# A change to a kernel

A Trainium2 kernel in raw Bass. Each change is traced through the code before it is run; then its result is given, and at the end why.

## The inputs

From the reference program:

~~~python
D_MODEL = 1024
BATCH = 1
SEQ = 256
DEPTH = 2
D_MIX = 2 * D_MODEL
SSD_WIDTH = D_MIX // 2
SSD_HEAD_DIM = 64
SSD_HEADS = SSD_WIDTH // SSD_HEAD_DIM
SSD_GROUPS = 2
SSD_STATE = 64
SSD_CONV = 4
SSD_CHUNK = 128
D_XBC = SSD_WIDTH + 2 * SSD_GROUPS * SSD_STATE
D_SSD_IN = SSD_WIDTH + D_XBC + SSD_HEADS
MLSTM_WIDTH = D_MIX // 4
MLSTM_HEAD_DIM = 128
MLSTM_HEADS = MLSTM_WIDTH // MLSTM_HEAD_DIM
MLSTM_CONV = 4
MLSTM_CHUNK = 128
D_MLSTM_IN = 2 * MLSTM_WIDTH + 2 * MLSTM_HEADS
RWKV_WIDTH = D_MIX // 4
RWKV_HEAD_DIM = 64
RWKV_HEADS = RWKV_WIDTH // RWKV_HEAD_DIM
RWKV_DECAY_RANK = 64
RWKV_AAA_RANK = 64
RWKV_GATE_RANK = 128
D_RWKV_IN = 3 * RWKV_WIDTH + RWKV_DECAY_RANK + RWKV_AAA_RANK + RWKV_GATE_RANK
D_IN = D_SSD_IN + D_MLSTM_IN + D_RWKV_IN
D_FF = 2816
FFN_HALF = 0.5
EPS = 1e-6
RWKV_GN_EPS = 64e-5
_first_inputs = first_inputs
_narrow_inputs = first_inputs
DEPTH_2 = 1
ATTN_WIDTH = D_MODEL // 2
CONV_WIDTH = D_MODEL - ATTN_WIDTH
HEAD_DIM = 64
CONV_K = 3
def setup_inputs(seed=0):
    out = dict(first_inputs(seed))
    for name, value in second_inputs(seed + 1).items():
        if name != "x":
            out[name + "_2"] = value
    return out
def setup_inputs(seed=0):
    import zlib
    import numpy as np
    out = dict(_drawn_inputs(seed))
    spreads = {}
    factors = {}
    for name, (base, spread) in spreads.items():
        noise = np.random.default_rng([zlib.crc32(name.encode()), seed]).standard_normal(out[name].shape)
        drawn = base * np.exp(spread * noise) if base else spread * noise
        out[name] = jnp.asarray(drawn.astype(out[name].dtype))
    for name, factor in factors.items():
        out[name] = (out[name] * factor).astype(out[name].dtype)
    return out
~~~

## The kernel

This version passes the check below. Parts that the changes do not touch are left out, as marked.

~~~python
from contextlib import ExitStack
import numpy as np
import concourse.bass as bass
from concourse import mybir
F32 = mybir.dt.float32
I32 = mybir.dt.int32
F32R = mybir.dt.float32r
ALU = mybir.AluOpType
ACT = mybir.ActivationFunctionType
AX = mybir.AxisListType
T = 256
D = 1024
# ... lines 13 to 24 left out
def columns(spec):
    at, out = 0, {}
# ... lines 27 to 36 left out
LC, LN = columns(LAYER_SPEC)
# ... lines 38 to 46 left out
CC, CN = columns(CONST_SPEC)
def in_parts(name, what):
    return name != "w_ada_2" and not (name == "w_in" and what[1] >= EARLY)
def blocks():
# ... lines 51 to 62 left out
    out.extend(("w_in_2", 0, ("two", n)) for n in range(12))
    out.extend(("w_out_2", 0, ("two", n)) for n in range(4))
    ffn("w_up_2", "w_down_2", 0)
# ... lines 66 to 72 stand in the diff
        self.sem, self.n, self.at = sem, 0, {}
    def up(self, *event):
        self.n += 1
        if event:
            self.at[event] = self.n
        return self.sem, 1
    def on(self, *event):
        return self.sem, self.at[event] if Signal.known else 1
    def last(self):
        return self.sem, self.n
    def clear(self):
        self.n, self.at = 0, {}
class Blank:
    def wait_ge(self, sem, n):
        return self
    def then_inc(self, sem, n):
        return self
    def matmul(self, *a, **k):
        return self
    def transpose(self, *a, **k):
        return self
    def activation(self, *a, **k):
        return self
    def tensor_tensor(self, *a, **k):
        return self
    def tensor_scalar(self, *a, **k):
        return self
    def scalar_tensor_tensor(self, *a, **k):
        return self
# ... lines 102 to 109 left out
    def memset(self, *a, **k):
        return self
# ... lines 112 to 115 left out
        self.do, self.passed = engine, {}
    def wait_ge(self, sem, n):
        if n > self.passed.get(id(sem), 0):
            self.passed[id(sem)] = n
            self.do.wait_ge(sem, n)
def in_turns(steps, turns, needs):
# ... lines 122 to 131 stand in the diff
        assert len(out) > before, done
# ... lines 133 to 151 stand in the diff
            return done["rwkv"] == steps["rwkv"]
        if s == "fin" and k == 0:
# ... lines 154 to 163 stand in the diff
                return all(done[n] == steps[n] for n in [*lanes, "scan", "proj", "ssd"])
            if k == 4:
                return done["fin"] == steps["fin"]
        return True
    return in_turns(steps, turns, needs)
def second_order_of(steps):
    attends = [f"att{j}" for j in range(4)]
    turns = ["proj", "conv", *attends, "norm1", "norm0", "first"]
    def needs(s, k, done):
        if s == "conv":
            return done["proj"] >= 2 * (20 + k) + 2
        if s in attends:
            return done["proj"] >= 24
        if s == "norm1" and k == 0:
            return done["conv"] == steps["conv"]
        if s == "norm0" and k == 0:
            return all(done[n] == steps[n] for n in attends)
        if s == "first":
# ... lines 182 to 184 left out
def hybrid_kernel(nc, xin, wst, lp, sp2, cst, out):
    ctx = ExitStack()
    with ctx:
        def sb(name, shape, dt=F32):
# ... lines 189 to 198 left out
        p_pe, p_act, p_dve, p_pool = sig("p_pe"), sig("p_act"), sig("p_dve"), sig("p_pool")
        s_pe, s_act, s_dve, s_pool = sig("s_pe"), sig("s_act"), sig("s_dve"), sig("s_pool")
        r_pe, r_act, r_dve, r_pool = sig("r_pe"), sig("r_act"), sig("r_dve"), sig("r_pool")
        l_pe, l_act, l_dve = ([sig(f"l_{n}{j}") for j in range(4)] for n in ("pe", "act", "dve"))
        d_pe, d_act, d_dve, d_pool = sig("d_pe"), sig("d_act"), sig("d_dve"), sig("d_pool")
# ... lines 204 to 211 left out
        bank = [ctx.enter_context(nc.psum_tensor(f"bank{i}", [128, 512], F32)) for i in range(8)]
# ... lines 213 to 217 left out
        C = sb("C", [128, CC["gs"]])
# ... lines 219 to 221 left out
        TT2 = sb("TT2", [128, 3, T])
# ... lines 223 to 227 left out
        with ExitStack() as part_a:
# ... lines 229 to 236 left out
            MS = sa("MS", [128, 2192])
# ... lines 238 to 244 left out
            XC = sa("XC", [128, 12, T])
            RW = sa("RW", [128, 8 * T])
            Y = sa("Y", [128, 16, T])
        with ExitStack() as part_d:
# ... lines 249 to 252 left out
            XEr, BIGr, _, XMr, _, XCr = (sr(n, list(q.shape)) for n, q in (
# ... lines 254 to 275 left out
        ident = C[:, CC["id"]:CC["id"] + 128]
# ... lines 277 to 280 left out
        m0 = C[:, CC["m0"]:CC["m0"] + 128]
        def lpc(name, i=0, p=slice(0, 128)):
            return LP[p, LC[name] + i:LC[name] + i + 1]
# ... lines 284 to 291 left out
        turn = {i: q for q, i in enumerate(splits)}
# ... lines 293 to 338 left out
            return p_pool.on("ada", what[1] // 12, what[1] % 12 + 8) if name == "w_ada_2" else p_pe.on("tile", l, 2 * what[1] + 1)
# ... lines 340 to 365 left out
        def dve_rsqrt(e, signal, src, n, scale, bias, at, event, floor=False):
# ... lines 367 to 450 left out
        def pe_ffn(e, f):
            gu, dn, l = ffn_names(f)
            for j in range(NF):
# ... lines 454 to 463 left out
                for h in range(2):
                    for k in range(KT):
                        if j + h == 0:
                            e.wait_ge(*x_low_on(f, k))
                        at = k * 256 + h * 128
# ... lines 469 to 482 left out
            for n in range(KT):
# ... lines 484 to 487 left out
                for h in range(2):
                    q = turn_of(dn, l, ("rows", n, h))
                    e.wait_ge(*low_on(q))
                    for k in range(11):
# ... lines 492 to 494 left out
                        m = three(e, b[:, 0:T], q, slice(k * 128, k * 128 + 128), HH[:, kk, :], HL[:, kk, :], kk == 0, kk == NF - 1)
                    m.then_inc(*f_pe.up("dn", f, n, h))
        def act_hidden(e, f, j):
            e.wait_ge(*f_dve.on("h", f, j))
            e.do.activation(HH[:, j, :], HT[:, j % 3, :], ACT.Copy).then_inc(*f_act.up("hh", f, j))
        def act_ffn(e, f):
# ... lines 501 to 506 stand in the diff
                if f == 4:
                    if j >= 2:
                        e.wait_ge(*f_dve.on("conv", j - 2))
# ... lines 510 to 513 left out
                    e.do.activation(FP[:, 2 * (j % 2):2 * (j % 2) + 2, 2:T + 2], b[:, :].rearrange("p (a t) -> p a t", a=2),
                                    ACT.Copy).then_inc(*f_act.up())
                    if j >= 2:
                        e.wait_ge(*f_dve.on("h", f, j - 2))
                    e.do.activation(FA[:, j % 2, :], b[:, T:2 * T], ACT.Identity, scale=spc("fw", 110 + j), bias=spc("fb", 22 + j)).then_inc(*f_act.up())
                    if j >= 3:
                        e.wait_ge(*f_pool.on("hl", f, j - 3))
                    e.do.activation(HT[:, j % 3, :], b[:, 0:T], ACT.Identity, scale=spc("fw", 88 + j), bias=spc("fb", j)).then_inc(*f_act.up("taken", f, j))
# ... lines 522 to 571 left out
        def dve_conv(e, j):
            q = FP[:, 2 * (j % 2):2 * (j % 2) + 2, :]
            e.wait_ge(*f_act.on("taken", 4, j))
            for d, ch, a, event in ((FA[:, j % 2, :], 22 + j, 1, "conv_g"), (HT[:, j % 3, :], j, 0, "conv")):
                e.do.scalar_tensor_tensor(d, q[:, a, 0:T], spc("fw", ch), d, ALU.mult, ALU.add).then_inc(*f_dve.up())
                e.wait_ge(*f_dve.last())
                e.do.scalar_tensor_tensor(d, q[:, a, 1:T + 1], spc("fw", 44 + ch), d, ALU.mult, ALU.add).then_inc(*f_dve.up(event, j))
        def dve_ffn(e, f):
            gu, dn, l = ffn_names(f)
            if f == 4:
                e.wait_ge(*b_act.on("xnh2", 0))
                e.do.memset(FP[:, :, 0:2], 0.0).then_inc(*f_dve.up("pads"))
# ... lines 584 to 589 stand in the diff
                    continue
                if f < 4 and j == 1:
# ... lines 592 to 599 left out
            for n in range(KT):
                for h in range(2):
                    if h == 1:
# ... lines 603 to 609 left out
                        if f < 3:
                            e.wait_ge(*f_act.on("xnh", f, n))
                            e.do.scalar_tensor_tensor(XNL[:, n, :], X[:, n, :], lpc("n1" if f == 1 else "nm", n), XNH[:, n, :].bitcast(F32),
                                                   ALU.mult, ALU.subtract).then_inc(*f_dve.up("xnl", f, n))
# ... lines 614 to 651 left out
        p64 = slice(0, 64)
        rate, mst, scl, w0h, a0h, oka, mid, gf1, m2 = (KP[:, a:b] for a, b in (
            (0, 1), (1, 2), (2, 14), (14, 18), (18, 22), (22, 26), (26, 42), (42, 50), (50, 54)))
        def conved(ch):
            return XC[:, ch, :] if ch < 8 else BC[:, ch - 8, :] if ch < 10 else XC[:, ch - 2, :]
        def tile_bank(i):
            return bank[2 + i % 4] if i < 14 else bank[i % 2]
        def ada_at(i):
            return (i - 4) // 2 if i % 2 == 0 and i >= 20 else None
        def is_conv(i):
# ... lines 662 to 669 stand in the diff
            return i % 2 == 1 and i // 2 < EARLY - AHEAD
        def pe_proj(e, l):
            f = 2 * l
            for i in range(43):
                n, s, b = i // 2, i % 2, tile_bank(i)
                for half in range(2):
                    if i < 40 and half == 0:
                        if i < 4:
                            e.wait_ge(*f_dve.on("add", f, 2 + i))
                        elif i < 14:
                            e.wait_ge(*p_dve.on("first", l, i - 4))
                        elif i < 16:
                            e.wait_ge(*p_act.on("rstd", l))
                        else:
                            e.wait_ge(*p_act.on("first", l, i - 2))
                            if ada_at(i - 2) is not None:
                                e.wait_ge(*p_dve.on("ada", l, ada_at(i - 2)))
                        if n < EARLY:
                            e.wait_ge(*low_on(turn_of("w_in", l, ("two", n))))
                        else:
                            e.wait_ge(*landed(place["w_in", l, ("two", n)]))
                            e.wait_ge(*p_dve.on("normed", l, 4))
                    if i < 40:
                        for kt in range(4 * half, 4 * half + 4):
                            at = slice(kt * 256 + s * 128, kt * 256 + s * 128 + 128)
                            if n < EARLY:
                                if i == 0:
                                    e.wait_ge(*f_dve.on("xnl", f, kt))
                                m = three(e, b[:, 0:T], turn_of("w_in", l, ("two", n)), at, XNH[:, kt, :], XNL[:, kt, :], kt == 0, kt == KT - 1)
                            else:
                                wt = ring[:, place["w_in", l, ("two", n)] % NSLOT, :]
                                m = e.do.matmul(b[:, 0:T], wt[:, at], XN[:, kt, :], start=kt == 0, stop=kt == KT - 1)
                        if half:
                            m.then_inc(*p_pe.up("tile", l, i))
                    if half and i == 0:
                        e.wait_ge(*f_pool.on("sum", f, KT - 2))
# ... lines 706 to 712 stand in the diff
                    if half and ada_at(i) is not None:
                        n = ada_at(i)
                        if i >= 40:
                            e.wait_ge(*p_act.on("first", l, 38))
                            e.wait_ge(*p_dve.on("ada", l, n - 1))
                        e.wait_ge(*p_pool.on("ada", l, n))
                        for s in range(2):
                            m = e.do.matmul(bank[0][:, 256 + s:257 + s], AD[:, n % 2, 128 * s:128 * s + 128], ones[:, 0:1], start=True, stop=True)
                        m.then_inc(*p_pe.up("ada", l, n))
                    yield
        def act_proj(e, l):
            for i in range(43):
# ... lines 725 to 731 stand in the diff
                    e.wait_ge(*p_dve.on("second", l, i - 2))
                    e.do.activation(TT2[:, (i - 2) % 3, :], conved(channel(i - 2)), ACT.Tanh).then_inc(*p_act.up("third", l, i - 2))
                if is_conv(i) or is_gate(i):
                    e.wait_ge(*p_pe.on("tile", l, i))
                    if ada_at(i) is not None:
                        e.wait_ge(*p_pe.on("ada", l, ada_at(i)))
                if is_conv(i):
                    e.wait_ge(*p_dve.on("start", l))
                    if i >= 18:
# ... lines 741 to 749 stand in the diff
        def dve_first(e, l, i):
            e.wait_ge(*p_pe.on("tile", l, i))
            e.wait_ge(*p_act.on("rstd", l))
            e.do.tensor_tensor(UP[:, i % 3, 1:T + 1], tile_bank(i)[:, 0:T], ACC[:, :], ALU.mult).then_inc(*p_dve.up("first", l, i))
        def dve_second(e, l, i):
            if i < 14:
                o = us[:, i, :]
                e.wait_ge(*p_pool.on("sub", l, i))
                e.do.scalar_tensor_tensor(o, o, lpc("mu", i), UP[:, i % 3, 1:T + 1], ALU.mult, ALU.add).then_inc(*p_dve.up("second", l, i))
# ... lines 759 to 773 stand in the diff
                else:
                    e.do.tensor_scalar(Y[:, o, :], q, 0.5, 0.5, ALU.mult, ALU.add).then_inc(*p_dve.up("second", l, i))
        def dve_start(e, l):
            e.wait_ge(*landed_lp(l))
            e.do.memset(XM[:, :, 0:3], 0.0).then_inc(*p_dve.up())
            e.do.memset(UP[:, :, 0:1], 0.0).then_inc(*p_dve.up())
            for i in range(3):
                e.do.memset(RW[64:128, i * T:i * T + T], 0.0).then_inc(*p_dve.up())
            e.do.tensor_scalar(LP[:, LC["sw"]:LC["sn"]], LP[:, LC["sw"]:LC["sn"]], 0.5, None, ALU.mult).then_inc(*p_dve.up("start", l))
            e.wait_ge(*p_dve.last())
        def dve_proj(e, l):
            for i in range(43):
# ... lines 786 to 788 left out
                if i == 0:
                    e.wait_ge(*p_pe.on("sums", l))
                    dve_rsqrt(e, p_dve, bank[0][:, 0:2], 2, 1.0 / D, EPS, 0, ("rstd", l))
# ... lines 792 to 821 left out
        def pool_proj(e, l):
            for step in range(86):
# ... lines 824 to 836 left out
                    e.do.tensor_tensor(AD[:, n % 2, :], wt[:, 0:256], wt[:, 256:512], ALU.add).then_inc(*p_pool.up("ada", l, n))
                n = (step - 4) // 4
                if 8 <= n < 20:
                    at = place["w_ada_2", 0, ("two", 12 * l + n - 8)]
# ... lines 841 to 851 left out
        cum2, ex2, nmm2 = (RW[:, i * T:i * T + T] for i in range(3))
        up = UP[:, :, :].rearrange("p n t -> p (n t)")
# ... lines 854 to 859 left out
        def colv(c, i):
            return COL[:, c * 192 + i * 64:c * 192 + i * 64 + 64]
        def pe_scan(e, l):
# ... lines 863 to 865 left out
            for name, o in (("wdf", b[0:64, 0:T]), ("wig", b[0:64, T:2 * T])):
                for kt in range(KT):
                    at = LC[name] + kt * 64
# ... lines 869 to 992 left out
        def dve_scan(e, l):
# ... lines 994 to 1039 left out
            e.do.tensor_tensor(ex, nmm, cum, ALU.subtract).then_inc(*s_dve.up("rows", l))
            yield
            yield
            for h in range(4):
                yield
                yield
                e.wait_ge(*s_act.on("wi", l, h))
                for c in range(2):
                    e.do.scalar_tensor_tensor(wT[:, c, :], b[:, c * 128:c * 128 + 128], colv(c, 2)[:, 32 + h:33 + h], m0, ALU.add,
# ... lines 1049 to 1051 left out
                e.wait_ge(*s_act.on("ww", l, h))
# ... lines 1053 to 1061 left out
                e.wait_ge(*s_act.on("den", l, h))
                e.do.tensor_tensor(den, den, emt, ALU.max).then_inc(*s_dve.up())
                e.wait_ge(*s_dve.last())
                e.do.reciprocal(den, den).then_inc(*s_dve.up())
# ... lines 1066 to 1072 stand in the diff
            yield
            yield
            yield
# ... lines 1076 to 1078 left out
            for h in range(4):
                o = Y[:, 8 + h, :]
                e.wait_ge(*s_pe.on("rstd rows", l, h // 2))
                e.do.scalar_tensor_tensor(o, o, lpc("mn", h), b[:, h % 2 * T:h % 2 * T + T], ALU.mult, ALU.mult).then_inc(*s_dve.up("normed", l, h))
                if h % 2:
                    dve_y_low(e, s_act, s_dve, l, 8 + h)
# ... lines 1085 to 1091 left out
        def dve_y_low(e, high, signal, l, k):
            yh, yl = y_parts(k)
            e.wait_ge(*high.on("yh", l, k))
            e.do.tensor_tensor(yl, Y[:, k, :], yh.bitcast(F32), ALU.subtract).then_inc(*signal.up("yl", l, k))
# ... lines 1096 to 1117 left out
        def pe_rwkv(e, l):
# ... lines 1119 to 1129 left out
            for j in range(4):
                e.wait_ge(*r_act.on("lora", l, j))
                at = LC["gup"] + 128 * j
# ... lines 1133 to 1248 left out
        half = (slice(0, 64), slice(64, 128))
# ... lines 1250 to 1258 left out
        def key_rows(j, which, c):
            at = 128 * j + 64 * which
# ... lines 1261 to 1266 left out
        def pe_lane(e, l, j):
# ... lines 1268 to 1307 left out
            for c in range(4):
# ... lines 1309 to 1329 left out
                at = 256 + 64 * c
# ... lines 1331 to 1368 left out
        def dve_lane(e, l, j):
# ... lines 1370 to 1396 left out
            for c in range(4):
                at = 3 * j + min(c, 2)
# ... lines 1399 to 1449 left out
        def dve_fin(e, l):
# ... lines 1451 to 1459 left out
            e.do.tensor_copy(frx.rearrange("p (n d) -> p n d", d=64), rn.unsqueeze(2).to_broadcast([128, 16, 64])).then_inc(*r_dve.up("heads rx", l))
            yield
            for j in range(4):
                q, o = yv[:, j, :], Y[:, 12 + j, :]
# ... lines 1464 to 1470 left out
        def pool_fin(e, l):
            for _ in range(3):
# ... lines 1473 to 1476 left out
        cb = MS[:, 0:512].rearrange("p (n l) -> p n l", n=4)
        bt, dte, S0 = MS[:, 512:640], MS[:, 640:656], MS[:, 656:1168]
        m4s = [MS[:, 1168:1680], MS[:, 1680:2192]]
# ... lines 1480 to 1486 stand in the diff
            e.wait_ge(*f_dve.on("add", 2 * l, 7))
            for g in range(2):
                for c in range(2):
                    s, pg, o = c * 128, slice(64 * g, 64 * g + 64), (2 * c + g) * 128
                    if g > c:
                        e.wait_ge(*d_pe.last())
                    e.do.matmul(b[:, o:o + 128], Bf[pg, s:s + 128], Cf[pg, s:s + 128], start=True, stop=True).then_inc(*d_pe.up("cb", l))
            yield
            e.wait_ge(*d_act.on("cb", l))
            e.do.transpose(b[:, 0:128], Bf[:, 0:128], ident).then_inc(*d_pe.up("bt", l))
            yield
# ... lines 1498 to 1508 stand in the diff
                    yield
                if c == 0:
                    yield
                    e.wait_ge(*d_dve.on("xe", l))
                    for g in range(2):
# ... lines 1514 to 1550 stand in the diff
                    for i in range(4):
                        s = T * i + c * 128
# ... lines 1553 to 1569 stand in the diff
            for c in range(2):
                yield
                yield
# ... lines 1573 to 1601 stand in the diff
            yield
            e.wait_ge(*s_act.on("cols", l))
            e.wait_ge(*p_pe.on("tile", l, 13))
            e.do.tensor_tensor(dte, COL[:, 384:400], colv(0, 0)[:, 0:16], ALU.subtract).then_inc(*d_dve.up("dte", l))
            yield
            for c in range(2):
# ... lines 1608 to 1615 stand in the diff
                    yield
                if c == 0:
                    e.wait_ge(*d_act.on("dte", l))
                    e.wait_ge(*d_dve.last())
                    e.do.tensor_tensor(xe.rearrange("p (h d) -> p h d", h=16), xd.rearrange("p (h d) -> p h d", h=16),
                                       dte.unsqueeze(2).to_broadcast([128, 16, 64]), ALU.mult).then_inc(*d_dve.up("xe", l))
# ... lines 1622 to 1663 stand in the diff
            yield
            e.wait_ge(*d_pe.on("rstd rows", l))
            for k in range(8):
                e.do.scalar_tensor_tensor(Y[:, k, :], Y[:, k, :], lpc("sn", k), b[:, k // 4 * T:k // 4 * T + T], ALU.mult, ALU.mult).then_inc(
                    *d_dve.up("normed", l, k))
# ... lines 1669 to 1676 stand in the diff
            yield
        def out_turn(l, n):
            return turn_of("w_out", l, ("deep", n))
        def act_ahead(e, l):
            for n in range(3):
                if n == 0:
                    for j in range(4):
                        e.wait_ge(*l_pe[j].on("Y", l, 3))
                    e.wait_ge(*s_dve.on("normed", l, 3))
# ... lines 1686 to 1691 left out
        def dve_ahead(e, l):
            for n in range(3):
                if n == 0:
                    for j in range(4):
                        e.wait_ge(*l_pe[j].on("Y", l, 3))
# ... lines 1697 to 1703 left out
        def pe_out_part(e, l, n, i0, i1):
            q = out_turn(l, n)
            for i in range(i0, i1):
# ... lines 1707 to 1709 left out
                m = three(e, bank[n][:, 0:T], q, slice(k * 128, k * 128 + 128), yh, yl, i == 0, i == 15)
            if i1 == 16:
                m.then_inc(*o_pe.up(l, n))
        def pe_ahead(e, l):
            yield
# ... lines 1715 to 1721 stand in the diff
        def pe_out(e, l):
            for n in range(KT):
                if n >= 2:
                    e.wait_ge(*low_on(out_turn(l, n)))
                    e.wait_ge(*(r_dve.on("y", l, n - 2) if n < 6 else s_dve.on("normed", l, 3) if n == 6 else d_dve.on("normed", l, 7)))
                pe_out_part(e, l, n, 12 if n < 2 else 0, 16)
        def act_out(e, l):
            for n in range(KT):
# ... lines 1730 to 1733 left out
                e.do.activation(XNH[:, n, :], X[:, n, :], ACT.Copy, scale=lpc("n2", n)).then_inc(*o_act.up("xnh", l, n))
                act_high(e, out_turn(l, n) + AHEAD)
        def dve_out(e, l):
            for n in range(KT):
                e.wait_ge(*o_pe.on(l, n))
                e.do.tensor_tensor(X[:, n, :], bank[n][:, 0:T], X[:, n, :], ALU.add).then_inc(*o_dve.up("add", l, n))
                e.wait_ge(*o_act.on("xnh", l, n))
                e.do.scalar_tensor_tensor(XNL[:, n, :], X[:, n, :], lpc("n2", n), XNH[:, n, :].bitcast(F32), ALU.mult, ALU.subtract).then_inc(
# ... lines 1742 to 1748 left out
        def dve_condition(e):
            e.wait_ge(s_sp, 16)
            e.do.tensor_copy(MOD[:, 56:64], SP2[:, SC["c"]:SC["c"] + 8]).then_inc(*m_dve.up("c"))
            e.wait_ge(*m_act.on("tanh"))
            e.do.tensor_scalar(MOD[:, 56:64], MOD[:, 56:64], 0.5, None, ALU.mult).then_inc(*m_dve.up())
            e.wait_ge(*m_dve.last())
            e.do.scalar_tensor_tensor(MOD[:, 48:56], MOD[:, 48:56], 1.0, MOD[:, 56:64], ALU.add, ALU.mult).then_inc(*m_dve.up("mod"))
        def act_condition(e):
            e.wait_ge(*m_dve.on("c"))
            e.do.activation(MOD[:, 48:56], MOD[:, 56:64], ACT.Tanh, scale=0.5).then_inc(*m_act.up("tanh"))
# ... lines 1759 to 1811 left out
        def pe_project2(e):
            for i in range(24):
# ... lines 1814 to 1818 left out
                for k in range(KT):
# ... lines 1820 to 1826 left out
                    else:
                        at = k * 256 + s * 128
# ... lines 1829 to 1996 left out
        def pe_out2_part(e, m, k0, k1):
            q = turn_of("w_out_2", 0, ("two", m // 2))
            for k in range(k0, k1):
                yh, yl = y2_parts(k)
                e.wait_ge(*(n_dve if k % 2 else n_pool)[k // 4].on("yl", k % 4))
                at = k * 256 + m % 2 * 128
# ... lines 2003 to 2055 left out
                e.do.scalar_tensor_tensor(X[:, k, :], X2[:, k, :], g2[:, k:k + 1], bank[7][:, 0:T], ALU.mult, ALU.mult).then_inc(*b_dve.up("normed", k))
# ... lines 2057 to 2100 left out
        orders = [None] * (DEPTH + 1)
# ... lines 2102 to 2114 left out
            pe_norm_x2(e, "end")
        def scalar(e):
            act_begin(e)
# ... lines 2118 to 2124 stand in the diff
                act_ffn(e, 2 * l + 1)
            act_begin2(e)
            together(orders[DEPTH], scalar_strands(e, DEPTH))
            act_out2(e)
            act_norm_mid(e)
            act_ffn(e, 4)
        def vector(e):
# ... lines 2132 to 2139 stand in the diff
                if l == DEPTH - 1:
                    dve_scales(e)
                dve_ffn(e, 2 * l + 1)
# ... lines 2143 to 2189 left out
        for l in (0, 1, DEPTH):
            steps = {}
# ... lines 2192 to 2206 left out
        def _(engine):
            tensor(Issue(engine))
        @blk.scalar
        def _(engine):
            scalar(Issue(engine))
        @blk.vector
        def _(engine):
            vector(Issue(engine))
        @blk.gpsimd
        def _(engine):
            gpsimd(Issue(engine))
        @blk.sync
        def _(engine):
# ... lines 2220 to 2223 left out
def lay_weights(w):
    plan = blocks()
    out = np.zeros((len(plan), 128, SLOT), np.float32)
    for i, (name, l, what) in enumerate(plan):
        a = w[name][l]
        kind = what[0]
        rows = a.reshape(-1, 128, a.shape[1])
        if kind == "pair":
            half, j = a.shape[1] // 2, what[1]
# ... lines 2233 to 2238 left out
        else:
            n = what[1]
            if name == "w_in":
                cols = [IN_TILES[2 * n], IN_TILES[2 * n + 1]]
            else:
                cols = [256 * n, 256 * n + 128]
# ... lines 2245 to 2297 left out
    def put(name, v, at=0):
# ... lines 2299 to 2334 left out
~~~

## The check

Each version is built for the chip and then run in the instruction-level simulator with its race detector on. The run must end, and the outputs must be finite and agree with the reference within bounds. A version can fail by a data race, a semaphore race, a deadlock, NaN or inf, wrong values, a read of memory that it has not written, or a refusal by the build. The simulator fills memory that was never written with NaN and refuses most reads of bytes that still belong to an earlier tile.

## Change 1, to the kernel above

~~~diff
--- before.py
+++ after.py
@@ -66,7 +66,7 @@
     return out
 SSD_X, SSD_DT, ML0, ML_IF, RW0 = 1024, 2304, 2320, 3344, 3352
 IN_TILES = ([RW0 + 128 * i for i in range(14)] + [ML0 + 128 * i for i in range(4)] + [2048, 2176]
-            + [SSD_X + 128 * i for i in range(8)] + [128 * i for i in range(8)] + [ML0 + 512 + 128 * i for i in range(4)])
+            + [SSD_X + 128 * i for i in range(8)] + [ML0 + 512 + 128 * i for i in range(4)] + [128 * i for i in range(8)])
 class Signal:
     known = False
     def __init__(self, sem):
@@ -122,10 +122,7 @@
     done, out = dict.fromkeys(steps, 0), []
     while any(done[s] < steps[s] for s in steps):
         before = len(out)
-        for turn in turns:
-            s = turn.split()[0]
-            if s != turn and not done["rwkv"] == steps["rwkv"]:
-                continue
+        for s in turns:
             if done[s] < steps[s] and needs(s, done[s], done):
                 out.append(s)
                 done[s] += 1
@@ -133,19 +130,17 @@
     return out
 def order_of(steps):
     lanes = [f"lane{j}" for j in range(4)]
-    turns = ["proj", "rwkv", "lane0", "lane1", "proj again", "lane2", "lane3", "scan", "ssd", "fin", "ahead"]
-    def conv_done(i):
+    turns = ["proj", "rwkv", "lane0", "proj", "lane1", "ssd", "lane2", "scan", "lane3", "ssd", "fin", "ahead"]
+    def tile_done(i):
         return 2 * (i + 3) + 2
-    def gate_done(o):
-        return 2 * (29 + o) + 2
     def needs(s, k, done):
         if s == "scan":
             if k == 0:
                 return done["proj"] >= 16
             if k in (10, 18, 26, 34):
-                return done["proj"] >= conv_done(14 + (k - 10) // 8)
+                return done["proj"] >= tile_done(14 + (k - 10) // 8)
             if k == 42:
-                return done["proj"] >= gate_done(11)
+                return done["proj"] >= tile_done(31)
         if s == "rwkv" and k == 0:
             return done["proj"] >= 30 and done["scan"] >= 10
         if s in lanes:
@@ -154,10 +149,10 @@
             return all(done[n] == steps[n] for n in lanes)
         if s == "ssd":
             if k == 0:
-                return done["scan"] >= 10 and done["proj"] >= conv_done(19)
+                return done["scan"] >= 11 and done["proj"] >= tile_done(19)
             if k in (2, 3):
-                return done["proj"] >= conv_done(19 + 4 * (k - 1))
-            if k == 6:
+                return done["proj"] >= tile_done(23 + 4 * (k - 2))
+            if k == 24:
                 return done["proj"] == steps["proj"]
         if s == "ahead":
             if k == 0:
@@ -501,6 +496,8 @@
             gu, dn, l = ffn_names(f)
             for j in range(NF):
                 act_high(e, turn_of(gu, l, ("pair", j)) + AHEAD)
+                if f == 0 and j == 8:
+                    act_condition(e)
                 if f < 4 and j == 1:
                     e.wait_ge(*f_pe.on("rows", f))
                     e.do.activation(ACC[:, :], bank[7][:, 0:T], ACT.Copy).then_inc(*f_act.up("rstd", f))
@@ -584,6 +581,8 @@
                 e.wait_ge(*f_dve.last())
             for j in range(NF):
                 dve_low(e, turn_of(gu, l, ("pair", j)) + AHEAD)
+                if f == 0 and j == 8:
+                    dve_condition(e)
                 if f < 4 and j == 0:
                     e.wait_ge(*f_pe.on("sums", f))
                     dve_rsqrt(e, f_dve, bank[6][:, 0:2], 2, 1.0 / D, EPS, 0, ("rstd", f))
@@ -662,8 +661,13 @@
             return 14 <= i < 28
         def is_gate(i):
             return 28 <= i < 40
+        def gate(i):
+            return i - 20 if i < 32 else i - 32
         def channel(i):
             return i - 4 if i < 18 else i - 10 if i < 20 else i - 20
+        def taps(i):
+            ch = channel(i)
+            return ("sw", ch, "sb", 10) if ch < 10 else ("mw", ch - 10, "mb", 4)
         def padded(i):
             return XM[:, i - 14, :] if i < 18 else XP[:, i % 3, :]
         def split_at(i):
@@ -706,7 +710,7 @@
                         e.wait_ge(*f_act.on("sq", f, KT - 1))
                         e.wait_ge(*f_dve.on("add", f, 0))
                         pe_rstd_sums(e, p_pe, ("sums", l), bank[0], [(ACC[:, :], SQ[:, 1, :])])
-                    if half and i == 1:
+                    if half and i == 2:
                         e.wait_ge(*p_dve.on("rstd", l))
                         e.wait_ge(*f_dve.on("add", f, 1))
                         pe_rows(e, p_pe, ("rows", l), bank[1], row)
@@ -725,7 +729,7 @@
                 yield
                 if split_at(i):
                     act_high(e, turn_of("w_in", l, ("two", i // 2)) + AHEAD)
-                if i == 1:
+                if i == 2:
                     e.wait_ge(*p_pe.on("rows", l))
                     e.do.activation(ACC[:, :], bank[1][:, 0:T], ACT.Copy).then_inc(*p_act.up("rstd", l))
                 if is_conv(i - 2):
@@ -741,9 +745,12 @@
                         e.wait_ge(*p_dve.on("xpads", l))
                     if i >= 21:
                         e.wait_ge(*p_dve.on("second", l, i - 3))
-                    e.do.activation(padded(i)[:, 3:T + 3], tile_bank(i)[:, 0:T], ACT.Copy).then_inc(*p_act.up("first", l, i))
+                    wn, wb, bn, nt = taps(i)
+                    e.do.activation(padded(i)[:, 3:T + 3], tile_bank(i)[:, 0:T], ACT.Copy).then_inc(*p_act.up())
+                    e.do.activation(conved(channel(i)), tile_bank(i)[:, 0:T], ACT.Identity, scale=lpc(wn, 3 * nt + wb), bias=lpc(bn, wb)).then_inc(
+                        *p_act.up("first", l, i))
                 if is_gate(i):
-                    e.do.activation(Y[:, i - 28, :], tile_bank(i)[:, 0:T], ACT.Copy, scale=0.5).then_inc(*p_act.up())
+                    e.do.activation(Y[:, gate(i), :], tile_bank(i)[:, 0:T], ACT.Copy, scale=0.5).then_inc(*p_act.up())
                     e.wait_ge(*p_dve.on("fourth" if i < 31 else "second", l, i - 3))
                     e.do.activation(TT2[:, i % 3, :], tile_bank(i)[:, 0:T], ACT.Tanh, scale=0.5).then_inc(*p_act.up("first", l, i))
                 yield
@@ -759,15 +766,15 @@
             elif i < 28:
                 ch, q = channel(i), padded(i)
                 o = conved(ch)
-                wn, wb, bn, nt = ("sw", ch, "sb", 10) if ch < 10 else ("mw", ch - 10, "mb", 4)
+                wn, wb, bn, nt = taps(i)
                 e.wait_ge(*p_act.on("first", l, i))
-                e.do.tensor_scalar(o, q[:, 3:T + 3], lpc(wn, 3 * nt + wb), lpc(bn, wb), ALU.mult, ALU.add).then_inc(*p_dve.up())
                 for tap in range(3):
-                    e.wait_ge(*p_dve.last())
+                    if tap:
+                        e.wait_ge(*p_dve.last())
                     e.do.scalar_tensor_tensor(o, q[:, tap:tap + T], lpc(wn, tap * nt + wb), o, ALU.mult, ALU.add).then_inc(
                         *(p_dve.up("second", l, i) if tap == 2 else p_dve.up()))
             else:
-                o, q = i - 28, TT2[:, i % 3, :]
+                o, q = gate(i), TT2[:, i % 3, :]
                 e.wait_ge(*p_act.on("first", l, i))
                 if o < 8:
                     e.do.scalar_tensor_tensor(Y[:, o, :], q, 1.0, Y[:, o, :], ALU.add, ALU.mult).then_inc(*p_dve.up("second", l, i))
@@ -1066,7 +1073,7 @@
                 e.wait_ge(*s_dve.last())
                 e.do.tensor_tensor(conved(10 + h), b[:, 0:256], den, ALU.mult).then_inc(*s_dve.up("h", l, h))
                 yield
-            e.wait_ge(*p_dve.on("second", l, 39))
+            e.wait_ge(*p_dve.on("second", l, 31))
             e.wait_ge(*s_dve.last())
             for h in range(4):
                 e.do.tensor_tensor(Y[:, 8 + h, :], Y[:, 8 + h, :], hs[:, h, :], ALU.mult).then_inc(*s_dve.up("y", l))
@@ -1480,7 +1487,6 @@
         xd, xe = XE[:, 0:1024], XE[:, 1024:2048]
         ces = [xe[:, 512 * g:512 * g + 512].rearrange("p (h l) -> p h l", h=4) for g in range(2)]
         Bf, Cf = BC[:, 0, :], BC[:, 1, :]
-        pair_bank = (bank[7], bank[0])
         def pe_ssd(e, l):
             b = bank[7]
             e.wait_ge(*p_dve.on("fourth", l, 19))
@@ -1498,11 +1504,12 @@
             for c in range(2):
                 s = c * 128
                 for hf in range(2):
-                    if c:
-                        e.wait_ge(*(d_dve.on("xd", l, c, 0) if hf else d_dve.on("mix", l, 0, 1, 0)))
+                    if hf:
+                        e.wait_ge(*d_dve.on("xd", l, c, 0))
                     else:
+                        e.wait_ge(*(d_dve.on("mix", l, 0, 3) if c else d_act.on("bt", l)))
+                    if c == 0:
                         e.wait_ge(*p_dve.on("fourth", l, 23 + 4 * hf))
-                        e.wait_ge(*(d_dve.on("xd", l, c, 0) if hf else d_act.on("bt", l)))
                     for j in range(4):
                         m = e.do.transpose(b[:, j * 128:j * 128 + 128], XC[:, 4 * hf + j, s:s + 128], ident)
                     m.then_inc(*d_pe.up("xt", l, c, hf))
@@ -1514,37 +1521,31 @@
                         m = e.do.matmul(b[64 * g:64 * g + 64, :], bt[:, 64 * g:64 * g + 64], xe[:, 512 * g:512 * g + 512], start=True, stop=True)
                     m.then_inc(*d_pe.up("S0", l))
                     yield
-                for r in range(2):
+                for i in range(4):
+                    if i:
+                        e.wait_ge(*d_dve.on("mix", l, c, i - 1))
+                    else:
+                        e.wait_ge(*(d_dve.on("xd", l, 1, 1) if c else d_act.on("S0", l)))
+                    for n in range(4):
+                        h = 8 * (n // 2) + 2 * i + n % 2
+                        m = e.do.matmul(b[:, n * 128:n * 128 + 128], ident[:, h:h + 1].to_broadcast([128, 128]), cum2[:, s:s + 128],
+                                        start=True, stop=True)
+                    m.then_inc(*d_pe.up("rows", l, c, i))
+                    yield
+                    e.wait_ge(*d_dve.on("m4", l, c, i))
+                    m4 = m4s[i % 2]
                     for g in range(2):
-                        o = pair_bank[g]
-                        if r:
-                            e.wait_ge(*d_dve.on("mix", l, c, 0, g))
-                        elif g:
-                            e.wait_ge(*(d_dve.on("mix", l, 0, 1, 1) if c else p_dve.on("ada", l, 19)))
-                        else:
-                            e.wait_ge(*(d_dve.on("xd", l, 1, 1) if c else d_act.on("S0", l)))
-                        for i in range(4):
-                            h = 4 * (2 * g + r) + i
-                            m = e.do.matmul(o[:, i * 128:i * 128 + 128], ident[:, h:h + 1].to_broadcast([128, 128]), cum2[:, s:s + 128],
-                                            start=True, stop=True)
-                        m.then_inc(*d_pe.up("rows", l, c, r, g))
+                        o = [b[64 * hh:64 * hh + 64, g * 128:g * 128 + 128] for hh in range(2)]
+                        for hh in range(2):
+                            h, n = 8 * g + 2 * i + hh, 2 * g + hh
+                            m = e.do.matmul(o[hh], xd[:, h * 64:h * 64 + 64], m4[:, n * 128:n * 128 + 128], start=True, stop=c == 0)
+                        if c:
+                            for hh in range(2):
+                                at = (2 * i + hh) * 64
+                                m = e.do.matmul(o[hh], S0[:, at:at + 64], ces[g][:, 2 * (i % 2) + hh, :], start=False, stop=True)
+                    m.then_inc(*d_pe.up("mix", l, c, i))
                     yield
-                    yield
-                    yield
-                    for g in range(2):
-                        e.wait_ge(*d_dve.on("m4", l, c, r, g))
-                        if c == 0 and r == 0 and g == 0:
-                            e.wait_ge(*d_dve.on("xd", l, 0, 1))
-                        for i in range(4):
-                            h = 4 * (2 * g + r) + i
-                            po = 64 * (h % 2)
-                            o = pair_bank[g][po:po + 64, (i // 2) * 128:(i // 2) * 128 + 128]
-                            m = e.do.matmul(o, xd[:, h * 64:h * 64 + 64], m4s[g][:, i * 128:i * 128 + 128], start=True, stop=c == 0)
-                            if c:
-                                m = e.do.matmul(o, S0[:, (h % 8) * 64:(h % 8) * 64 + 64], ces[g][:, i, :], start=False, stop=True)
-                        m.then_inc(*d_pe.up("mix", l, c, r, g))
-                    yield
-                    yield
+            yield
             for g in range(2):
                 e.wait_ge(*d_act.on("sq", l, g))
                 for c in range(2):
@@ -1553,17 +1554,18 @@
                         m = e.do.matmul(b[:, 2 * g + c:2 * g + c + 1], (xd, xe)[g][:, s:s + 128], ones[:, 0:1], start=i == 0, stop=i == 3)
             m.then_inc(*d_pe.up("sums", l))
             yield
-            yield
             e.wait_ge(*d_dve.on("rstd", l))
             pe_rows(e, d_pe, ("rstd rows", l), b, SM[:, 132:136])
             yield
+            yield
         def act_ssd(e, l):
+            b = bank[7]
             e.wait_ge(*d_pe.on("cb", l))
             e.wait_ge(*p_pe.on("tile", l, 13))
-            e.do.activation(MS[:, 0:512], bank[7][:, :], ACT.Copy).then_inc(*d_act.up("cb", l))
+            e.do.activation(MS[:, 0:512], b[:, :], ACT.Copy).then_inc(*d_act.up("cb", l))
             yield
             e.wait_ge(*d_pe.on("bt", l))
-            e.do.activation(bt, bank[7][:, 0:128], ACT.Copy).then_inc(*d_act.up("bt", l))
+            e.do.activation(bt, b[:, 0:128], ACT.Copy).then_inc(*d_act.up("bt", l))
             e.wait_ge(*d_dve.on("dte", l))
             e.do.activation(dte, dte, ACT.Exp).then_inc(*d_act.up("dte", l))
             yield
@@ -1573,29 +1575,28 @@
                 if c == 0:
                     yield
                     e.wait_ge(*d_pe.on("S0", l))
-                    e.do.activation(S0, bank[7][:, :], ACT.Copy).then_inc(*d_act.up("S0", l))
+                    e.do.activation(S0, b[:, :], ACT.Copy).then_inc(*d_act.up("S0", l))
                     yield
-                for r in range(2):
-                    yield
-                    for g in range(2):
-                        pg = slice(64 * g, 64 * g + 64)
-                        e.wait_ge(*d_dve.on("rows", l, c, r, g))
-                        e.do.activation(m4s[g], m4s[g], ACT.Exp).then_inc(*d_act.up("m4", l, c, r, g))
-                        if c:
-                            e.do.activation(ces[g][pg, :, :], pair_bank[g][pg, :].rearrange("p (h l) -> p h l", h=4), ACT.Exp).then_inc(
-                                *d_act.up("ce", l, r, g))
-                    yield
-                    yield
+                for i in range(4):
+                    m4 = m4s[i % 2]
+                    e.wait_ge(*d_dve.on("rows", l, c, i))
+                    e.do.activation(m4, m4, ACT.Exp).then_inc(*d_act.up("m4", l, c, i))
+                    if c:
+                        for g in range(2):
+                            pg, n = slice(64 * g, 64 * g + 64), 2 * (i % 2)
+                            e.do.activation(ces[g][pg, n:n + 2, :], b[pg, 256 * g:256 * g + 256].rearrange("p (h l) -> p h l", h=2), ACT.Exp).then_inc(
+                                *d_act.up("ce", l, i))
                     yield
                     yield
             for g in range(2):
-                e.wait_ge(*d_dve.on("mix", l, 1, 1, 1))
+                e.wait_ge(*d_dve.on("gated", l, g))
                 e.do.activation((xd, xe)[g].rearrange("p (n t) -> p n t", t=T), Y[:, 4 * g:4 * g + 4, :], ACT.Square).then_inc(*d_act.up("sq", l, g))
             yield
             yield
             for k in range(8):
                 e.wait_ge(*d_dve.on("normed", l, k))
                 e.do.activation(y_parts(k)[0], Y[:, k, :], ACT.Copy).then_inc(*d_act.up("yh", l, k))
+            yield
             yield
         def dve_ssd(e, l):
             b = bank[7]
@@ -1608,8 +1609,6 @@
                 s = c * 128
                 for hf in range(2):
                     e.wait_ge(*d_pe.on("xt", l, c, hf))
-                    if c:
-                        e.wait_ge(*d_pe.on("mix", l, 0, 1, 1))
                     e.do.tensor_tensor(xd[:, 512 * hf:512 * hf + 512].rearrange("p (h d) -> p h d", h=8), b[:, :].rearrange("p (h d) -> p h d", h=8),
                                        colv(c, 1)[:, 8 * hf:8 * hf + 8].unsqueeze(2).to_broadcast([128, 8, 64]), ALU.mult).then_inc(
                                            *d_dve.up("xd", l, c, hf))
@@ -1622,42 +1621,37 @@
                     yield
                     e.wait_ge(*d_pe.on("S0", l))
                     e.do.memset(xe[64:128, 0:512], 0.0).then_inc(*d_dve.up())
-                    e.do.memset(xe[0:64, 512:1024], 0.0).then_inc(*d_dve.up())
+                    e.do.memset(xe[0:64, 512:1024], 0.0).then_inc(*d_dve.up("zeros", l))
                     yield
-                for r in range(2):
+                for i in range(4):
+                    m4 = m4s[i % 2]
+                    e.wait_ge(*d_pe.on("rows", l, c, i))
+                    for n in range(4):
+                        h = 8 * (n // 2) + 2 * i + n % 2
+                        e.do.scalar_tensor_tensor(m4[:, n * 128:n * 128 + 128], b[:, n * 128:n * 128 + 128], colv(c, 0)[:, h:h + 1], m0,
+                                                  ALU.subtract, ALU.min).then_inc(*d_dve.up("rows", l, c, i))
+                    e.wait_ge(*d_act.on("m4", l, c, i))
+                    m4 = m4.rearrange("p (g h l) -> p g h l", g=2, h=2)
+                    e.do.tensor_tensor(m4, m4, cb[:, 2 * c:2 * c + 2, :].unsqueeze(2).to_broadcast([128, 2, 2, 128]), ALU.mult).then_inc(
+                        *d_dve.up("m4", l, c, i))
+                    if c:
+                        e.wait_ge(*d_act.on("ce", l, i))
+                        for g in range(2):
+                            pg, n = slice(64 * g, 64 * g + 64), 2 * (i % 2)
+                            ce = ces[g][pg, n:n + 2, :]
+                            e.do.tensor_tensor(ce, ce, Cf[pg, 128:256].unsqueeze(1).to_broadcast([64, 2, 128]), ALU.mult).then_inc(*d_dve.up("m4", l, c, i))
+                    yield
+                    e.wait_ge(*d_pe.on("mix", l, c, i))
                     for g in range(2):
-                        m4 = m4s[g]
-                        e.wait_ge(*d_pe.on("rows", l, c, r, g))
-                        e.wait_ge(*s_act.on("cols", l))
-                        for i in range(4):
-                            h = 4 * (2 * g + r) + i
-                            e.do.scalar_tensor_tensor(m4[:, i * 128:i * 128 + 128], pair_bank[g][:, i * 128:i * 128 + 128], colv(c, 0)[:, h:h + 1], m0,
-                                                      ALU.subtract, ALU.min).then_inc(*d_dve.up("rows", l, c, r, g))
+                        o = XC[:, 4 * g + i, s:s + 128]
+                        e.do.scalar_tensor_tensor(o, o, lpc("sd", 4 * g + i), b[:, g * 128:g * 128 + 128], ALU.mult, ALU.add).then_inc(
+                            *d_dve.up("mix", l, c, i))
                     yield
-                    yield
-                    for g in range(2):
-                        pg = slice(64 * g, 64 * g + 64)
-                        if c:
-                            ceq = ces[g][pg, :, :]
-                            e.wait_ge(*d_act.on("ce", l, r, g))
-                            e.do.tensor_tensor(ceq, ceq, Cf[pg, 128:256].unsqueeze(1).to_broadcast([64, 4, 128]), ALU.mult).then_inc(*d_dve.up())
-                        m4 = m4s[g].rearrange("p (h l) -> p h l", h=4)
-                        e.wait_ge(*d_act.on("m4", l, c, r, g))
-                        e.do.tensor_tensor(m4, m4, cb[:, 2 * c + g, :].unsqueeze(1).to_broadcast([128, 4, 128]), ALU.mult).then_inc(
-                            *d_dve.up("m4", l, c, r, g))
-                    yield
-                    yield
-                    for g in range(2):
-                        q, p = 2 * g + r, m4s[g][:, 0:256]
-                        e.wait_ge(*d_pe.on("mix", l, c, r, g))
-                        for jj in range(2):
-                            j = 2 * q + jj
-                            e.do.scalar_tensor_tensor(p[:, jj * 128:jj * 128 + 128], XC[:, j, s:s + 128], lpc("sd", j),
-                                                      pair_bank[g][:, jj * 128:jj * 128 + 128], ALU.mult, ALU.add).then_inc(*d_dve.up())
-                        e.wait_ge(*d_dve.last())
-                        yo = Y[:, 2 * q:2 * q + 2, s:s + 128]
-                        e.do.tensor_tensor(yo, yo, p.rearrange("p (n t) -> p n t", n=2), ALU.mult).then_inc(*d_dve.up("mix", l, c, r, g))
-                    yield
+            e.wait_ge(*p_dve.on("second", l, 39))
+            e.wait_ge(*d_dve.last())
+            for g in range(2):
+                yo = Y[:, 4 * g:4 * g + 4, :]
+                e.do.tensor_tensor(yo, yo, XC[:, 4 * g:4 * g + 4, :], ALU.mult).then_inc(*d_dve.up("gated", l, g))
             yield
             e.wait_ge(*d_pe.on("sums", l))
             dve_rsqrt(e, d_dve, b[:, 0:4], 4, 1.0 / 512, EPS, 128, ("rstd", l))
@@ -1669,8 +1663,9 @@
                 if k % 2:
                     dve_y_low(e, d_act, d_dve, l, k)
             yield
+            yield
         def pool_ssd(e, l):
-            for _ in range(30):
+            for _ in range(27):
                 yield
             for k in (0, 2, 4, 6):
                 pool_y_low(e, d_act, d_pool, l, k)
@@ -1715,7 +1710,9 @@
             yield
             for n in range(2):
                 e.wait_ge(*low_on(out_turn(l, n)))
-                e.wait_ge(*(d_dve.on("normed", l, 7) if n == 0 else p_act.on("first", l, 39)))
+                e.wait_ge(*p_act.on("first", l, 38 + n))
+                if n == 0:
+                    e.wait_ge(*p_dve.on("ada", l, 19))
                 pe_out_part(e, l, n, 0, 12)
                 yield
             yield
@@ -2118,7 +2115,6 @@
             for l in range(DEPTH):
                 act_ffn(e, 2 * l)
                 if l == 0:
-                    act_condition(e)
                     act_masks(e)
                 together(orders[l], scalar_strands(e, l))
                 act_out(e, l)
@@ -2132,8 +2128,6 @@
             dve_begin(e)
             for l in range(DEPTH):
                 dve_ffn(e, 2 * l)
-                if l == 0:
-                    dve_condition(e)
                 dve_start(e, l)
                 together(orders[l], vector_strands(e, l))
                 dve_out(e, l)
~~~

### Trace

1. Hunks, in order.
 - `IN_TILES`: the four ML gate tiles move to 28..31 and the SSD gates to 32..39.
 - `in_turns` and `order_of`: turn list, `tile_done`, scan 42, ssd 0/2/3/24.
 - `act_ffn`, `dve_ffn`: `act_condition` and `dve_condition` move to f=0, j=8 (MOD, m_act, m_dve, s_sp).
 - `gate`, `taps` are new; `pe_rows` and the ACC copy move from i=1 to i=2 (bank 1).
 - `act_proj`: ACT now writes the first convolution tap into XC/BC; DVE loses its `tensor_scalar`.
 - `dve_scan`: waits for `second` 31 instead of 39.
 - ssd: 4 rounds per chunk on bank 7 alone, MS (m4s), xe (ces), XC in place, then `gated` on Y; `pool_ssd` 27 yields.
 - `pe_ahead`: new waits for bank 0.

2. Tile map. `gate(i)` gives 28..31 → 8..11 and 32..39 → 0..7. `IN_TILES` index 28 is `ML0 + 512`, index 32 is column 0. `lay_weights` reads the same list, so weights and Y rows agree. Sigmoid is chosen by `o < 8` being false, so tiles 28..31 take it. The scan multiplies Y[8..11] and `p_dve.on("second", l, 31)` is the last of those four. Its order gate is `tile_done(31)` = 70 steps, which covers loop 34.

3. First tap on ACT. For i=14, `taps` gives channel 10: `("mw", 0, "mb", 4)`, scale column 12, bias 0, as the removed instruction had. For i=27, channel 7: ("sw", 7, "sb", 10), scale column 37. Are the halved weights ready? ACT waits `p_dve.on("start", l)` first, and that event sits on the halving of LP. DVE tap 0 waits `p_act.on("first", l, i)`, carried by the second activation; its count includes the padded copy's increment. Taps 1 and 2 wait `last()`. PE reuses bank i%2 only after `first` i-2, now after both reads.

4. Could ACT overwrite XC or BC while layer 0 still reads it? ACT first waits for `tile` i of layer 1, which PE issues after its layer 0 transposes and output matmuls, and after waits on the layer's residual adds. DVE readers of XC precede those adds. The aliases of XC are set in lines left out, but a tile of index 14 or more stands behind the whole FFN on PE.

5. Rows at i=2. PE tile 2 writes bank 4 and rows go to bank 1, unused until tile 15. ACC is read by PE sums at i=0 and written by ACT after rows. Could DVE block in `dve_first(0)` on `rstd` while PE tile 2 needs a low part from DVE? Tile 2 needs split turn 1. The value of AHEAD is not printed; `act_ahead` and `dve_ahead` run n=0..2 and `act_out` continues at `+ AHEAD`, which suggests 3, so turn 1 would be split during the FFN. ACT's split at i=1 also precedes its wait at i=2. No cycle is printed.

6. Condition at j=8. ACT does `act_high` for turn 8+AHEAD and then waits `m_dve.on("c")`. DVE does `dve_low` for the same turn, copies, waits `tanh`. The high part DVE needs was issued before ACT stopped, and earlier DVE trips need only earlier ACT trips. The remaining question is when SP2 is loaded: `e.wait_ge(s_sp, 16)` now comes earlier, and the sync lines are left out. Only a load queued behind blocks that this FFN frees could hang.

7. Yields of ssd. PE: 2, then chunk 0 2+2+8=12, chunk 1 2+8=10, so segment 24 follows the last mix; then 4 more, 28. ACT: squares in segment 24, `yh` in 26, 28 yields. DVE: `gated` in 24, rstd in 25, normed in 26, 28 yields. Pool: work in segment 27, then one yield, 28. S0 is segment 5 on PE, ACT and DVE. `k == 24` demands all of proj, so `second` 39 is issued on DVE before `gated` waits on it. ssd 2 and 3 ask for tiles 23 and 27, matching the `fourth` waits.

8. One round, c=0, i=0. Rows heads for n=0..3 are 0,1,8,9. DVE writes m4 slot n with `colv(c, 0)[:, h]`, ACT takes Exp after the fourth increment, DVE multiplies by cb blocks 0 and 1, grouped (g, h, l). Three free dimensions agree in shape, [128,2,2,128]. Mix head h=8g+2i+hh goes to partitions 64·hh, column g·128. DVE adds it to XC channel 4g+i, which holds heads 8g+2i and the next. At i=3 the heads are 6,7,14,15, channels 3 and 7.

9. Chunk 1 and PSUM. ACT reads bank 7 for ces only after DVE's four row reads (`rows` wait); DVE then touches only SBUF until `ce`, and PE mix waits the last `m4` increment, after both ce products. So no two engines share bank 7. PE opens hh=0 (quadrants 0,1) and hh=1 (quadrants 2,3) before the S0 additions. The Trainium skill's PSUM page says the clear covers the bank times the written quadrants, so the second start leaves the first group's bits. Group g=1 then clears bits of g=0's finished columns, data kept.

10. ces indices. `n = 2*(i%2)`: rounds 0 and 2 use slots 0,1; rounds 1 and 3 use 2,3. Does round 2 overwrite what mix 0 reads? ACT waits `rows` of round 2, and DVE had waited `mix` of round 1 by then. Off-group halves are the memset zeros, written before any chunk 1 `m4`. S0 column (2i+hh)·64 is the head within its group.

11. Reuse. xd of chunk 1 follows DVE's own wait on `mix` 0,3. Transposes of chunk 1 read columns 128..255 while DVE writes 0..127. m4s[i%2] is rewritten after `mix` i-2. Squares overwrite xd and xe after `gated`, which follows every mix. `gated` waits `d_dve.last()` and `second` 39, and covers all eight XC rows.

12. Ahead. Bank 0 now ends with tile 38 and ada 19: `first` 38 and `p_dve.on("ada", l, 19)` cover both readers. Bank 1 ends with tile 39: `first` 39. The old wait on `normed` 7 went with SSD's use of bank 0. Waits on the Y parts inside `pe_out_part` are left out; `normed` never covered all the low parts, so it cannot have been their only guard. Bank 7 in `pe_out` keeps `normed` 7.

13. Does the doubled "proj" turn break anything? Each turn rechecks `done[s] < steps[s]`, and all engines share one order. Earlier writes to Y[8..11] could matter if hidden code used those rows as scratch; no printed line does.

14. Weighing: no printed line yields a fault. The riskiest new access is ACT's read of bank 7 for ces beside DVE and PE, closed by `e.wait_ge(*d_dve.on("rows", l, c, i))` and `e.wait_ge(*d_act.on("ce", l, i))`. The unseen SP2 load and aliases leave some doubt. The forecast is a pass.

Verdict before the run: it passes the check (chance of passing: 83 in 100).

### Result

The version passed the check.

## Why change 1 passed

A near version failed with a data race:

~~~text
PsumBankConflict: PSUM bank conflict (core 0): Activation READ(bank7) and the earlier DVE READ(bank7) both use PSUM bank 7, partitions 0-31, and nothing orders them: the earlier instruction is DVE instruction #503 and engine Activation is only synchronized with DVE instructions through #499.
[cut]
~~~

From that version to this one:

~~~diff
--- before.py
+++ after.py
@@ -1580,12 +1580,11 @@
                 for i in range(4):
                     m4 = m4s[i % 2]
+                    e.wait_ge(*d_dve.on("rows", l, c, i))
+                    e.do.activation(m4, m4, ACT.Exp).then_inc(*d_act.up("m4", l, c, i))
                     if c:
-                        e.wait_ge(*d_pe.on("rows", l, c, i))
                         for g in range(2):
                             pg, n = slice(64 * g, 64 * g + 64), 2 * (i % 2)
                             e.do.activation(ces[g][pg, n:n + 2, :], b[pg, 256 * g:256 * g + 256].rearrange("p (h l) -> p h l", h=2), ACT.Exp).then_inc(
                                 *d_act.up("ce", l, i))
-                    e.wait_ge(*d_dve.on("rows", l, c, i))
-                    e.do.activation(m4, m4, ACT.Exp).then_inc(*d_act.up("m4", l, c, i))
                     yield
                     yield
@@ -1632,4 +1631,8 @@
                         e.do.scalar_tensor_tensor(m4[:, n * 128:n * 128 + 128], b[:, n * 128:n * 128 + 128], colv(c, 0)[:, h:h + 1], m0,
                                                   ALU.subtract, ALU.min).then_inc(*d_dve.up("rows", l, c, i))
+                    e.wait_ge(*d_act.on("m4", l, c, i))
+                    m4 = m4.rearrange("p (g h l) -> p g h l", g=2, h=2)
+                    e.do.tensor_tensor(m4, m4, cb[:, 2 * c:2 * c + 2, :].unsqueeze(2).to_broadcast([128, 2, 2, 128]), ALU.mult).then_inc(
+                        *d_dve.up("m4", l, c, i))
                     if c:
                         e.wait_ge(*d_act.on("ce", l, i))
@@ -1637,9 +1640,5 @@
                             pg, n = slice(64 * g, 64 * g + 64), 2 * (i % 2)
                             ce = ces[g][pg, n:n + 2, :]
-                            e.do.tensor_tensor(ce, ce, Cf[pg, 128:256].unsqueeze(1).to_broadcast([64, 2, 128]), ALU.mult).then_inc(*d_dve.up())
-                    e.wait_ge(*d_act.on("m4", l, c, i))
-                    m4 = m4.rearrange("p (g h l) -> p g h l", g=2, h=2)
-                    e.do.tensor_tensor(m4, m4, cb[:, 2 * c:2 * c + 2, :].unsqueeze(2).to_broadcast([128, 2, 2, 128]), ALU.mult).then_inc(
-                        *d_dve.up("m4", l, c, i))
+                            e.do.tensor_tensor(ce, ce, Cf[pg, 128:256].unsqueeze(1).to_broadcast([64, 2, 128]), ALU.mult).then_inc(*d_dve.up("m4", l, c, i))
                     yield
                     e.wait_ge(*d_pe.on("mix", l, c, i))
~~~

The easiest place to break is bank 7 in chunk 1, which serves three engines in every round. PE writes the rows, DVE reads all four 128-column blocks, and ACT reads the same blocks on partitions `pg` to form `ces`.

In the near version ACT waited only for `e.wait_ge(*d_pe.on("rows", l, c, i))` before that read. DVE was released by the same PE event, so both engines could read the bank together. The message names this kind of pair: Activation READ and DVE READ of bank 7, partitions 0-31, DVE #503 with ACT synchronized only through #499. The pair is likely the g=0 `ces` activation and one of the `scalar_tensor_tensor` row reads.

Here `e.wait_ge(*d_dve.on("rows", l, c, i))` stands before both ACT instructions. Its count is the fourth row read's increment. DVE then works in SBUF and waits for `ce` and `mix` before it reads the bank again. PE's `m4` wait covers the last `ce` product, because both products also carry `up("m4", l, c, i)`.

The deciding rule is in the Trainium skill's page "PSUM — Partial Sum Buffer", and the message agrees: two engines on one bank and quadrant collide, reads against reads included. By that page, such an overlap on trn2 gives error 1004 and mostly wrong read data. The near version on a chip: not run.

The trace in hindsight. The forecast was right. Step 9 decided it: it placed ACT's bank 7 read after DVE's four row reads and PE's mix after both `ce` products, and step 14 named that read as the riskiest. Recounted, the 28 segments, the 70 steps of `tile_done(31)`, the scale columns 12 and 37 and the heads 6, 7, 14, 15 hold. One clause of step 11 is inexact: the chunk 1 transposes do not run while DVE writes columns 0..127, since PE first waits for `d_dve.on("mix", l, 0, 3)`, the last of those writes; the conclusion stands.

Step 4 leans on the left-out aliases of XC, step 5 on a guess at AHEAD, step 6 on the unseen SP2 load, and steps 12 and 13 on left-out lines. The pass settles the possible hangs of steps 5 and 6 and shows no race from the aliases in the simulator; it says nothing about the chip.

To carry over. When an engine's read of a PSUM bank moves or is added beside another engine's read of the same bank and quadrant, check that waits, direct or through another engine, order it after that engine's last read, or that engine's reads after it, and that both do not wait only on the same matmul that filled the bank.
